# A change to a kernel

A Trainium2 kernel in Tile for eight cores. Each change is traced through the code before it is run; then its result is given, and at the end why.

## The reference

~~~python
import math
import jax, jax.numpy as jnp
from jax import lax
import numpy as np
D_MODEL = 2048
BATCH = 1
SEQ = 256
DEPTH = 1
EPS = 1e-6
CHUNK = 128
A_GROUPS = 8
A_WIDTH = 1024
A_GROUP_DIM = A_WIDTH // A_GROUPS
B_WIDTH = 1024
SHORT_CONV = 3
ATTN_HEADS = 8
ATTN_HEAD_DIM = 128
C_WIDTH = ATTN_HEADS * ATTN_HEAD_DIM
IDX_HEADS = 16
IDX_HEAD_DIM = 64
TOPK_MAX = 256
Q_BLOCK = 128
NUM_BUCKETS = 32
MAX_DISTANCE = 128
NEG_INF = -1e30
SECTION_SIZES = (
    A_WIDTH, A_WIDTH, A_WIDTH,
    B_WIDTH, B_WIDTH, B_WIDTH, B_WIDTH,
    C_WIDTH, C_WIDTH, C_WIDTH, C_WIDTH,
    IDX_HEADS * IDX_HEAD_DIM, IDX_HEAD_DIM, IDX_HEADS,
    D_MODEL, D_MODEL, D_MODEL,
)
IN_COLS = 18512
kernel_name = "hybrid_gated_sgu_shortconv_dsa"
def rmsnorm(x, g):
    xf = x.astype(jnp.float32)
    y = xf * lax.rsqrt(jnp.mean(xf * xf, axis=-1, keepdims=True) + EPS)
    return (y * g.astype(jnp.float32)).astype(x.dtype)
def t5_bucket(dist):
    n = jnp.maximum(dist, 0)
    max_exact = NUM_BUCKETS // 2
    nf = jnp.maximum(n, 1).astype(jnp.float32)
    large = max_exact + (jnp.log(nf / max_exact) / math.log(MAX_DISTANCE / max_exact)
                         * (NUM_BUCKETS - max_exact)).astype(jnp.int32)
    large = jnp.minimum(large, NUM_BUCKETS - 1)
    return jnp.where(n < max_exact, n, large)
def split_columns(p):
    outs = []
    off = 0
    for size in SECTION_SIZES:
        outs.append(p[..., off:off + size])
        off += size
    return outs
def spatial_gating(u, v, ws, bias):
    b_, L, _ = v.shape
    n_chunks = L // CHUNK
    mask = jnp.tril(jnp.ones((CHUNK, CHUNK), dtype=bool))
    ws = jnp.where(mask[None], ws, jnp.zeros_like(ws))
    v5 = v.reshape(b_, n_chunks, CHUNK, A_GROUPS, A_GROUP_DIM)
    mixed = jnp.einsum('gts,bnsgc->bntgc', ws, v5) + bias.T[None, None, :, :, None]
    return u * mixed.reshape(b_, L, A_WIDTH)
def short_gated_conv(gate_b, gate_c, x_in, conv_w):
    cx = gate_c * x_in
    conv = lax.conv_general_dilated(
        cx, conv_w[:, None, :].astype(cx.dtype), window_strides=(1,),
        padding=[(SHORT_CONV - 1, 0)], dimension_numbers=('NWC', 'WIO', 'NWC'),
        feature_group_count=B_WIDTH)
    return gate_b * conv
def dsa_attention(q, k, v, iq, ik, iw, rel_bias, topk):
    b_, L, _ = q.shape
    nb = L // Q_BLOCK
    qb_all = q.reshape(b_, nb, Q_BLOCK, ATTN_HEADS, ATTN_HEAD_DIM).swapaxes(0, 1)
    iq_all = iq.reshape(b_, nb, Q_BLOCK, IDX_HEADS, IDX_HEAD_DIM).swapaxes(0, 1)
    iw_all = (iw * (IDX_HEADS ** -0.5 * IDX_HEAD_DIM ** -0.5)).reshape(
        b_, nb, Q_BLOCK, IDX_HEADS).swapaxes(0, 1)
    k4 = k.reshape(b_, L, ATTN_HEADS, ATTN_HEAD_DIM)
    v4 = v.reshape(b_, L, ATTN_HEADS, ATTN_HEAD_DIM)
    key_pos = jnp.arange(L, dtype=jnp.int32)
    starts = jnp.arange(nb, dtype=jnp.int32) * Q_BLOCK
    scale = ATTN_HEAD_DIM ** -0.5
    gather = jax.vmap(lambda tb, ib: tb[ib])
    def block(args):
        qb, iqb, iwb, start = args
        qpos = start + jnp.arange(Q_BLOCK, dtype=jnp.int32)
        rel = jax.nn.relu(jnp.einsum('bqhd,bsd->bqsh', iqb, ik))
        score = jnp.einsum('bqsh,bqh->bqs', rel, iwb).astype(jnp.float32)
        causal = key_pos[None, None, :] <= qpos[None, :, None]
        score = jnp.where(causal, score, NEG_INF)
        _, idx = lax.top_k(score, topk)
        k_sel = gather(k4, idx)
        v_sel = gather(v4, idx)
        dist = qpos[None, :, None] - idx
        bias = rel_bias[t5_bucket(dist)].astype(jnp.float32)
        logits = jnp.einsum('bqhd,bqkhd->bqhk', qb, k_sel).astype(jnp.float32) * scale
        logits = logits + jnp.transpose(bias, (0, 1, 3, 2))
        logits = jnp.where((dist >= 0)[:, :, None, :], logits, NEG_INF)
        p = jax.nn.softmax(logits, axis=-1)
        return jnp.einsum('bqhk,bqkhd->bqhd', p.astype(v_sel.dtype), v_sel)
    out = lax.map(block, (qb_all, iq_all, iw_all, starts))
    return out.swapaxes(0, 1).reshape(b_, L, C_WIDTH)
def setup_float32(seed: int = 0) -> dict:
    key = jax.random.key(0)
    ks = jax.random.split(key, 14)
    f32 = jnp.float32
    nrm = lambda k, shape, s: jax.random.normal(k, shape, f32) * s
    return {
        "x": nrm(ks[0], (BATCH, SEQ, D_MODEL), 1.0),
        "norm_g": 1.0 + nrm(ks[1], (DEPTH, D_MODEL), 0.02),
        "w_in": nrm(ks[2], (DEPTH, D_MODEL, IN_COLS), D_MODEL ** -0.5),
        "a_ws": nrm(ks[3], (DEPTH, A_GROUPS, CHUNK, CHUNK), CHUNK ** -0.5),
        "a_b": 1.0 + nrm(ks[4], (DEPTH, A_GROUPS, CHUNK), 0.1),
        "b_conv": nrm(ks[5], (DEPTH, SHORT_CONV, B_WIDTH), SHORT_CONV ** -0.5),
        "p_a": nrm(ks[6], (DEPTH, A_WIDTH, D_MODEL), A_WIDTH ** -0.5),
        "p_b": nrm(ks[7], (DEPTH, B_WIDTH, D_MODEL), B_WIDTH ** -0.5),
        "p_c": nrm(ks[8], (DEPTH, C_WIDTH, D_MODEL), C_WIDTH ** -0.5),
        "w_o": nrm(ks[9], (DEPTH, D_MODEL, D_MODEL), D_MODEL ** -0.5),
        "rel_bias": nrm(ks[10], (NUM_BUCKETS, ATTN_HEADS), 0.5),
        "final_g": 1.0 + nrm(ks[11], (D_MODEL,), 0.02),
    }
def reference_float32(x, norm_g, w_in, a_ws, a_b, b_conv, p_a, p_b, p_c, w_o, rel_bias, final_g):
    L = x.shape[1]
    topk = min(TOPK_MAX, L // 4)
    for l in range(DEPTH):
        h = rmsnorm(x, norm_g[l])
        proj = jnp.einsum('bsd,de->bse', h, w_in[l])
        (a_u, a_v, a_z, b_bg, b_cg, b_x, b_z, c_q, c_k, c_v, c_z,
         i_q, i_k, i_w, g_a, g_b, g_c) = split_columns(proj)
        y_a = spatial_gating(a_u, a_v, a_ws[l], a_b[l]) * jax.nn.silu(a_z)
        y_b = short_gated_conv(b_bg, b_cg, b_x, b_conv[l]) * jax.nn.silu(b_z)
        y_c = dsa_attention(c_q, c_k, c_v, i_q, i_k, i_w, rel_bias, topk) * jax.nn.silu(c_z)
        m = (jax.nn.sigmoid(g_a) * (y_a @ p_a[l])
             + jax.nn.sigmoid(g_b) * (y_b @ p_b[l])
             + jax.nn.sigmoid(g_c) * (y_c @ p_c[l]))
        x = x + m @ w_o[l]
    return rmsnorm(x, final_g)
_drawn_inputs = setup_float32
def setup_float32(seed=0):
    import zlib
    import numpy as np
    out = dict(_drawn_inputs(seed))
    spreads = {}
    factors = {'norm_g': 3.01, 'final_g': 8.444, 'a_b': 5.079, 'rel_bias': 4.338}
    for name, (base, spread) in spreads.items():
        noise = np.random.default_rng([zlib.crc32(name.encode()), seed]).standard_normal(out[name].shape)
        drawn = base * np.exp(spread * noise) if base else spread * noise
        out[name] = __import__('jax').numpy.asarray(drawn.astype(out[name].dtype))
    for name, factor in factors.items():
        out[name] = (out[name] * factor).astype(out[name].dtype)
    return out
def setup_inputs():
    return {k: jnp.asarray(v).astype(jnp.bfloat16) for k, v in setup_float32(0).items()}
def reference(**inputs):
    out = reference_float32(**{k: v.astype(jnp.float32) for k, v in inputs.items()})
    return jax.tree.map(lambda v: v.astype(jnp.bfloat16), out)
~~~

## The kernel

This version passes the check below.

~~~python
import math
import ml_dtypes
import numpy as np
from concourse import bass, mybir
from concourse.libnrt import PhysicalAddress, get_dma_mask_from_physical, logical_to_physical_core_id
ALL = ("core_a", "core_b", "hbm")
BF = mybir.dt.bfloat16
F32 = mybir.dt.float32
ACT = mybir.ActivationFunctionType
ALU = mybir.AluOpType
AX = mybir.AxisListType
NEG = -1e30
GONE = -3e38
EVEN = (11264, 8192, 1024, 0, 2048, 6144)
ODD = (7168, 10240, 9216, 5120, 4096, 3072)
AHEAD = 10
GATES = (12368, 14416, 16464)
def input_shard_spec():
    return {
        "a_ws": (None, ALL, None, None),
        "a_b": (None, ALL, None),
        "b_conv": (None, None, ALL),
        "p_a": (None, None, ALL),
        "p_b": (None, None, ALL),
        "p_c": (None, None, ALL),
        "w_o": (None, None, ALL),
        "rel_bias": (None, ALL),
        "final_g": (ALL,),
    }
def bf(a):
    return np.ascontiguousarray(np.asarray(a, dtype=np.float32).astype(ml_dtypes.bfloat16))
def consts():
    p = np.arange(128)
    ident = np.eye(128)
    sel = np.zeros((16, 4, 128))
    for g in range(4):
        sel[4 * (p // 32) + g, g, p] = 1
    e = (p[:, None] % 32 == np.arange(32)[None, :]).astype(np.float32)
    tril = (np.arange(128)[None, :] <= p[:, None]).astype(np.float32)
    table = np.concatenate([e, tril], axis=1)
    n = 255 - np.arange(256)
    nf = np.maximum(n, 1).astype(np.float32)
    large = 16 + (np.log(nf / np.float32(16)) / np.float32(math.log(8.0)) * np.float32(16)).astype(np.int32)
    bucket = np.where(n < 16, n, np.minimum(large, 31))
    onehot = np.zeros((32, 256))
    onehot[bucket, np.arange(256)] = 1
    causal = np.where(np.arange(256)[None, :] <= np.arange(256)[:, None], 0.0, NEG)
    return bf(ident), bf(sel.reshape(16, 512)), bf(table), bf(onehot), bf(causal)
def send_pair(tc, cc, recv, src, dst):
    for arm in tc.SwitchCoreId([mybir.EngineType.Pool], n=128):
        base = arm.logical - arm.logical % 8
        me = arm.logical % 8
        phys = tuple(logical_to_physical_core_id(base + r, arm.node_id_4, trn_type="TRN2") for r in range(8))
        par = me & 1
        pa = PhysicalAddress.from_phys(phys[me ^ 1])
        m = get_dma_mask_from_physical(arm.pa.phys, phys[me ^ 1])
        cc.remote_dma_fused([bass.RemoteDMATransfer(dma_engine_mask=m, srcs=[src[:, 1 - par]], dsts=[bass.Dst(dst[:, par], rid=pa.rid, pnc=pa.pnc, write_sem=recv.sem)])])
    cc.wait_inc(recv, 16, acquire=[dst[:]])
class Stream:
    def __init__(self, nc, pool, sources):
        self.nc, self.pool, self.sources, self.tiles = nc, pool, sources, []
    def load(self, last):
        while len(self.tiles) <= min(last, len(self.sources) - 1):
            t = self.pool.tile([128, 4, 256], BF, name="w")
            self.nc.sync.dma_start(out=t[:], in_=self.sources[len(self.tiles)])
            self.tiles.append(t)
    def get(self, i):
        self.load(i + AHEAD)
        return self.tiles[i]
def send_first(tc, cc, recv, src, dst):
    for arm in tc.SwitchCoreId([mybir.EngineType.Pool], n=128):
        base = arm.logical - arm.logical % 8
        me = arm.logical % 8
        first = logical_to_physical_core_id(base, arm.node_id_4, trn_type="TRN2")
        pa = PhysicalAddress.from_phys(first)
        m = get_dma_mask_from_physical(arm.pa.phys, first)
        cc.remote_dma_fused([bass.RemoteDMATransfer(dma_engine_mask=m, srcs=[src[:, 0:130]], dsts=[bass.Dst(dst[:, me, 0:130], rid=pa.rid, pnc=pa.pnc, write_sem=recv.sem)])])
        if me == 0:
            cc.wait_inc(recv, 96, acquire=[dst[:]])
def kernel(tc, ins, outs):
    nc = tc.nc
    x, out = ins["x"][0], outs[0][0]
    w_in = ins["w_in"][0].rearrange("(k p) c -> p k c", p=128)
    ident_np, sel_np, table_np, onehot_np, causal_np = consts()
    sel_d = nc.inline_tensor(sel_np, name="sel_d")
    ident_d = nc.inline_tensor(ident_np, name="ident_d")
    table_d = nc.inline_tensor(table_np, name="table_d")
    onehot_d = nc.inline_tensor(onehot_np, name="onehot_d")
    causal_d = nc.inline_tensor(causal_np, name="causal_d")
    scratch = nc.dram_tensor("bias_rows", [128, 512], BF)
    with tc.sbuf_pool(name="sb", bufs=1) as sb, tc.sbuf_pool(name="wp", bufs=12) as wp, \
            tc.psum_pool(name="acc", bufs=3) as acc, tc.psum_pool(name="trp", bufs=2) as trp, tc.psum_pool(name="att", bufs=3) as att:
        def T(shape, dt, name):
            return sb.tile(shape, dt, name=name)
        rik = T([64, 8, 32], BF, "rik")
        rq = T([128, 8, 2, 32], BF, "rq")
        r1 = T([128, 2, 3, 256], BF, "r1")
        r2 = T([128, 2, 2, 256], BF, "r2")
        r3 = T([128, 2, 1, 256], BF, "r3")
        rk = T([80, 8, 32], F32, "rk")
        rmask = T([32, 8, 256], BF, "rmask")
        yall = [T([128, 8, 256], BF, f"yall{i}") for i in range(3)]
        mall = [T([128, 8, 128], BF, f"mall{i}") for i in range(4)]
        fin = [T([128, 8, 132], F32, f"fin{i}") for i in range(2)]
        g1 = T([128, 2, 3, 256], BF, "g1")
        g2 = T([128, 2, 2, 256], BF, "g2")
        g3 = T([128, 2, 1, 256], BF, "g3")
        wi_own = T([128, 2, 80], BF, "wi_own")
        xn = T([128, 4, 2, 512], BF, "xn")
        def load_x(eng, b):
            eng.dma_start(out=xn[:, b], in_=x[:, 512 * b:512 * b + 512].rearrange("(h p) c -> p h c", p=128))
        ident_t = T([128, 128], BF, "ident")
        ident = ident_t[:]
        rows = T([16, 128], BF, "rows")
        rows3 = T([3, 128], BF, "rows3")
        load_x(nc.sync, 0)
        load_x(nc.scalar, 1)
        nc.sync.dma_start(out=rows[:], in_=ins["norm_g"][0].rearrange("(k p) -> k p", p=128))
        load_x(nc.scalar, 2)
        nc.gpsimd.memset(ident, 0.0)
        nc.gpsimd.affine_select(out=ident, in_=ident, pattern=[[-1, 128]], compare_op=ALU.not_equal, fill=1.0, base=0, channel_multiplier=1)
        zeros = T([128, 512], BF, "zeros")
        nc.vector.memset(zeros[:], 0.0)
        frow = T([128, 512], BF, "frow")
        nc.vector.memset(frow[:, 256:512], NEG)
        warm = T([128, 8], F32, "warm")
        nc.vector.memset(warm[:], 0.0)
        nc.scalar.activation(out=warm[:, 0:1], in_=warm[:, 1:2], func=ACT.Tanh)
        pid = nc.sync.partition_id()
        par = pid % 2
        def pair_cols(j):
            return EVEN[j] + 128 * pid + par * (ODD[j] - EVEN[j] - 128)
        pieces = []
        for col in [pair_cols(j) for j in range(6)] + [g + 256 * pid for g in GATES]:
            pieces += [w_in[:, 4 * b:4 * b + 4, bass.ds(col, 256)] for b in range(4)]
        for name in ("p_a", "p_b", "p_c"):
            v = ins[name][0].rearrange("(r p) c -> p r c", p=128)
            pieces += [v[:, 4 * b:4 * b + 4, :] for b in range(2)]
        v = ins["w_o"][0].rearrange("(r p) c -> p r c", p=128)
        pieces += [v[:, 4 * b:4 * b + 4, :] for b in range(4)]
        st_ = Stream(nc, wp, pieces)
        st_.load(0)
        load_x(nc.sync, 3)
        st_.load(4)
        rb = T([32, 1], BF, "rb")
        nc.sync.dma_start(out=rb[:], in_=ins["rel_bias"][:, :])
        onehot = T([32, 256], BF, "onehot")
        nc.sync.dma_start(out=onehot[:], in_=onehot_d[:])
        st_.load(5)
        nc.sync.dma_start(out=wi_own[:], in_=w_in[:, bass.ds(2 * pid, 2), 12288:12368])
        st_.load(9)
        table = T([128, 160], BF, "table")
        eye32, tril = table[:, 0:32], table[:, 32:160]
        sel = T([80, 4, 128], BF, "sel")
        for i in range(2):
            nc.vector.memset(fin[i][:], 0.0)
        causal = T([32, 256], BF, "causal")
        ws = T([128, 128], BF, "ws")
        ab = T([128, 128], BF, "ab")
        with tc.manual_schedule(), tc.collective(replica_groups=[list(range(8))], shared_outs=[t[:] for t in (rik, rq, r1, r2, r3, rk, rmask, *yall, *mall, *fin)], sems=13) as cc:
            s = cc.sems
            def gather(dst, src, sem):
                cc.remote_dma_broadcast_einops(dst, src, remote_sem=sem, repeat="R p f -> S p R f")
                cc.wait_inc(sem, 16, acquire=[dst])
            ppid = nc.gpsimd.partition_id()
            apar = nc.scalar.partition_id() % 2
            vpar = nc.vector.partition_id() % 2
            idle = att.tile([128, 512], F32, name="at")
            for i in range(5):
                nc.tensor.matmul(idle[:], lhsT=zeros[:, 0:128], rhs=zeros[:], start=True, stop=True)
            ones = T([128, 128], BF, "ones")
            nc.gpsimd.memset(ones[:], 1.0)
            mhalf = T([128, 2], F32, "mhalf")
            nc.gpsimd.memset(mhalf[:], -0.5)
            eps = T([128, 1], F32, "eps")
            nc.gpsimd.memset(eps[:], 1e-6)
            xT = T([128, 16, 256], BF, "xT")
            ss = T([128, 2, 4], F32, "ss")
            junk = T([128, 512], BF, "junk")
            junk2 = T([128, 512], BF, "junk2")
            ps0 = acc.tile([128, 2, 256], F32, name="ps")
            def transposes(b):
                pool, name = ((trp, "tp"), (att, "at"))[b % 2]
                tiles = [pool.tile([128, 4, 256], BF, name=name) for _ in range(2)]
                for kk in range(4):
                    for h in range(2):
                        nc.tensor.transpose(tiles[kk % 2][:, kk // 2, 128 * h:128 * h + 128], xn[:, b, h, 128 * kk:128 * kk + 128], ident)
                return tiles
            def scaled(b, tiles):
                for kk in range(4):
                    k = 4 * b + kk
                    if kk % 2:
                        nc.scalar.activation(out=xT[:, k, :], in_=tiles[1][:, kk // 2, :], func=ACT.Copy, scale=gcol[:, k:k + 1])
                    else:
                        nc.vector.tensor_scalar(out=xT[:, k, :], in0=tiles[0][:, kk // 2, :], scalar1=gcol[:, k:k + 1], scalar2=None, op0=ALU.mult)
            def squares(b):
                nc.scalar.activation(out=junk[:], in_=xn[:, b, 0, :], func=ACT.Square, accum_out=ss[:, 0, b:b + 1])
                nc.vector.scalar_tensor_tensor(out=junk2[:], in0=xn[:, b, 1, :], scalar=1.0, in1=xn[:, b, 1, :], op0=ALU.mult, op1=ALU.mult, accum_out=ss[:, 1, b:b + 1])
            def part(ps, base, b):
                w = st_.get(base + b)
                for kk in range(4):
                    k = 4 * b + kk
                    for h in range(2):
                        nc.tensor.matmul(ps[:, h, :], lhsT=w[:, kk, 128 * h:128 * h + 128], rhs=xT[:, k, :], start=k == 0 and h == 0, stop=k == 15 and h == 1)
            t0 = transposes(0)
            gp = att.tile([128, 4, 256], BF, name="at")
            nc.tensor.transpose(gp[:, 0, 0:16], rows[0:16, :], ident[0:16, 0:16])
            gcol = T([128, 16], F32, "gcol")
            nc.vector.tensor_copy(out=gcol[:], in_=gp[:, 0, 0:16])
            scaled(0, t0)
            scaled(1, transposes(1))
            squares(0)
            scaled(2, transposes(2))
            squares(1)
            part(ps0, 0, 0)
            scaled(3, transposes(3))
            squares(2)
            squares(3)
            for b in range(1, 4):
                part(ps0, 0, b)
            s2 = T([128, 2], F32, "s2")
            nc.vector.tensor_reduce(out=s2[:], in_=ss[:], axis=AX.X, op=ALU.add)
            nc.vector.tensor_scalar(out=s2[:], in0=s2[:], scalar1=1.0 / 2048, scalar2=1e-6, op0=ALU.mult, op1=ALU.add)
            rstd = T([128, 2], F32, "rstd")
            nc.gpsimd.tensor_tensor(out=rstd[:], in0=s2[:], in1=mhalf[:], op=ALU.pow)
            xk = T([128, 2, 256], BF, "xk")
            nc.gpsimd.tensor_copy(out=xk[:], in_=xT[:, bass.ds(ppid * 2, 2), :])
            xown = T([128, 2, 256], BF, "xown")
            nc.gpsimd.tensor_copy(out=xown[:], in_=xn[:, bass.ds(ppid // 2, 1), :, bass.ds((ppid % 2) * 256, 256)].rearrange("p o h c -> p (o h) c"))
            nc.sync.dma_start(out=causal[:], in_=causal_d[bass.ds(pid * 32, 32), :])
            nc.sync.dma_start(out=table[:], in_=table_d[:])
            nc.sync.dma_start(out=sel[64:80].rearrange("p g c -> p (g c)"), in_=sel_d[:])
            nc.sync.dma_start(out=ws[:], in_=ins["a_ws"][0, 0])
            ps1 = acc.tile([128, 2, 256], F32, name="ps")
            part(ps1, 4, 0)
            part(ps1, 4, 1)
            diag = T([128, 2, 2, 128], BF, "diag")
            rbw = T([32, 128], BF, "rbw")
            nc.vector.tensor_copy(out=rbw[:], in_=rb[:].to_broadcast([32, 128]))
            rhi = T([128, 2], BF, "rhi")
            nc.vector.tensor_copy(out=rhi[:], in_=rstd[:])
            rlo = T([128, 2], F32, "rlo")
            nc.vector.tensor_tensor(out=rlo[:], in0=rstd[:], in1=rhi[:], op=ALU.subtract)
            rp = att.tile([128, 512], F32, name="at")
            for part_, v in enumerate((rstd, rlo)):
                for h in range(2):
                    nc.vector.tensor_scalar(out=diag[:, part_, h, :], in0=ident, scalar1=v[:, h:h + 1], scalar2=None, op0=ALU.mult)
                nc.tensor.matmul(rp[:, 0:256], lhsT=ones[:], rhs=diag[:, part_].rearrange("p h q -> p (h q)"), start=part_ == 0, stop=part_ == 1)
            rbc = T([128, 256], F32, "rbc")
            nc.scalar.activation(out=rbc[:], in_=rp[:, 0:256], func=ACT.Copy)
            rbc2 = rbc[:].unsqueeze(1).to_broadcast([128, 2, 256])
            def evac(dst, ps):
                nc.vector.tensor_tensor(out=dst, in0=ps, in1=rbc2, op=ALU.mult)
            evac(g1[:, :, 0, :], ps0[:])
            cc.remote_dma_broadcast_einops(rq[:], g1[:, :, 0, :], remote_sem=s[1], rearrange="R p h (S q) -> S p R h q")
            nc.sync.dma_start(out=rows3[:], in_=ins["b_conv"][0])
            nc.sync.dma_start(out=ab[:], in_=ins["a_b"][0].to_broadcast([128, 128]))
            kp = att.tile([128, 512], F32, name="at")
            for k in range(2):
                nc.tensor.matmul(kp[0:80, 0:256], lhsT=wi_own[:, k, :], rhs=xk[:, k, :], start=k == 0, stop=k == 1)
            kpart = T([80, 256], F32, "kpart")
            nc.scalar.activation(out=kpart[:], in_=kp[0:80, 0:256], func=ACT.Copy)
            cc.remote_dma_broadcast_einops(rk[:], kpart[:], remote_sem=s[1], rearrange="R p (S q) -> S p R q")
            cc.wait_inc(s[1], 32, acquire=[rk[:], rq[:]])
            part(ps1, 4, 2)
            fp = att.tile([128, 512], F32, name="at")
            nc.tensor.matmul(fp[:, 0:256], lhsT=rbw[:], rhs=onehot[:], start=True, stop=True)
            nc.scalar.activation(out=frow[:, 0:256], in_=fp[:, 0:256], func=ACT.Copy)
            nc.scalar.dma_start(out=scratch[:, :], in_=frow[:])
            part(ps1, 4, 3)
            evac(g1[:, :, 1, :], ps1[:])
            def section(base):
                ps = acc.tile([128, 2, 256], F32, name="ps")
                for b in range(4):
                    part(ps, base, b)
                return ps
            ps2 = acc.tile([128, 2, 256], F32, name="ps")
            def part2(b):
                w = st_.get(8 + b)
                for kk in range(4):
                    k = 4 * b + kk
                    for t in range(2):
                        nc.tensor.matmul(ps2[:, t, :], lhsT=xT[:, k, 128 * t:128 * t + 128], rhs=w[:, kk, :], start=k == 0 and t == 0, stop=k == 15 and t == 1)
            part2(0)
            part2(1)
            iko = T([64, 32], BF, "iko")
            iwT = T([80, 32], BF, "iwT")
            with nc.allow_low_precision(reason="the sums of eight float32 terms are rounded once"):
                nc.vector.tensor_reduce(out=iko[:], in_=rk[0:64].rearrange("p r q -> p q r"), axis=AX.X, op=ALU.add)
                nc.vector.tensor_reduce(out=iwT[64:80, :], in_=rk[64:80].rearrange("p r q -> p q r"), axis=AX.X, op=ALU.add)
            gather(rik[:], iko[:], s[0])
            wsm = T([128, 128], BF, "wsm")
            nc.vector.tensor_tensor(out=wsm[:], in0=ws[:], in1=tril, op=ALU.mult)
            part2(2)
            wps = att.tile([128, 4, 128], F32, name="at")
            for g in range(4):
                nc.tensor.matmul(wps[:, 0, 32 * g:32 * g + 32], lhsT=sel[64:80, g, :], rhs=iwT[64:80, :], start=g == 0, stop=g == 3)
            dg = T([128, 4, 32], BF, "dg")
            nc.vector.tensor_tensor(out=dg[:], in0=wps[:, 0, :].rearrange("p (g q) -> p g q", g=4), in1=eye32.unsqueeze(1).to_broadcast([128, 4, 32]), op=ALU.mult)
            part2(3)
            for t in range(2):
                nc.scalar.activation(out=g1[:, :, 2, 128 * t:128 * t + 128], in_=ps2[:, t, :].rearrange("p (h c) -> p h c", h=2), func=ACT.Copy, scale=rstd[:, t:t + 1])
            nc.scalar.activation(out=r1[:, bass.ds(apar, 1)], in_=g1[:, bass.ds(apar, 1)], func=ACT.Copy)
            send_pair(tc, cc, s[2], g1, r1)
            bias = T([128, 2, 256], BF, "bias")
            ikT = T([128, 256], BF, "ikT")
            for t in range(2):
                nc.vector.tensor_tensor(out=ikT[64 * t:64 * t + 64, :], in0=rik[:].rearrange("p r f -> p (r f)"), in1=rbc[0:64, :], op=ALU.mult)
            iq = T([128, 2, 4, 32], BF, "iq")
            nc.vector.tensor_copy(out=iq[:], in_=rq[:, 0:8:2].rearrange("p r h q -> p h r q"))
            relu = T([128, 4, 256], BF, "relu")
            ps3 = acc.tile([128, 2, 256], F32, name="ps")
            part(ps3, 12, 0)
            for t in range(2):
                rs = att.tile([128, 512], F32, name="at")
                for h in range(2):
                    nc.tensor.matmul(rs[:, 256 * h:256 * h + 256], lhsT=iq[64 * t:64 * t + 64, h].rearrange("p r q -> p (r q)"), rhs=ikT[64 * t:64 * t + 64, :], start=True, stop=True)
                nc.scalar.activation(out=relu[:, t::2, :], in_=rs[:].rearrange("p (a b) -> p a b", a=2), func=ACT.Relu)
            part(ps3, 12, 1)
            sp = att.tile([128, 512], F32, name="at")
            for g in range(4):
                nc.tensor.matmul(sp[0:32, 0:256], lhsT=dg[:, g, :], rhs=relu[:, g, :], start=g == 0, stop=g == 3)
            score = T([32, 256], F32, "score")
            nc.vector.tensor_tensor(out=score[:], in0=sp[0:32, 0:256], in1=causal[:], op=ALU.add)
            part(ps3, 12, 2)
            tp = trp.tile([128, 4, 256], BF, name="tp")
            nc.tensor.transpose(tp[:, 0, 0:128], wsm[:], ident)
            nc.tensor.transpose(tp[:, 1, 0:3], rows3[:], ident[0:3, 0:3])
            taps = T([128, 3], F32, "taps")
            nc.scalar.activation(out=taps[:], in_=tp[:, 1, 0:3], func=ACT.Copy)
            wsT = T([128, 128], BF, "wsT")
            nc.scalar.activation(out=wsT[:], in_=tp[:, 0, 0:128], func=ACT.Copy)
            part(ps3, 12, 3)
            for h in range(2):
                nc.sync.dma_start(out=bias[:, h, :], in_=bass.AP(scratch, 255 - 128 * h, [[511, 128], [1, 256]]))
            top = T([32, 8], F32, "top")
            for i in range(8):
                nc.vector.max(out=top[:], in_=score[:])
                nc.vector.match_replace(out=score[:], in_to_replace=top[:], in_values=score[:], imm_value=GONE)
                if i == 4:
                    evac(g2[:, :, 0, :], ps3[:])
            mask = T([32, 256], BF, "mask")
            nc.vector.tensor_scalar(out=mask[:], in0=score[:], scalar1=-2e38, scalar2=NEG, op0=ALU.is_gt, op1=ALU.mult)
            gather(rmask[:], mask[:], s[4])
            qT, kT, cz, cv, av = r1[:, 1, 0, :], r1[:, 0, 1, :], r1[:, 1, 1, :], r1[:, 1, 2, :], r1[:, 0, 2, :]
            sps = att.tile([128, 512], F32, name="at")
            nc.tensor.matmul(sps[:, 0:128], lhsT=qT[:, 0:128], rhs=kT[:, 0:128], start=True, stop=True)
            nc.tensor.matmul(sps[:, 128:384], lhsT=qT[:, 128:256], rhs=kT, start=True, stop=True)
            mp = att.tile([128, 512], F32, name="at")
            for n in range(2):
                nc.tensor.matmul(mp[:, 128 * n:128 * n + 128], lhsT=av[:, 128 * n:128 * n + 128], rhs=wsT[:], start=True, stop=True)
            def silu2(z, name):
                t = T([128, 256], BF, "t" + name)
                nc.scalar.activation(out=t[:], in_=z, func=ACT.Tanh, scale=0.5)
                o = T([128, 256], BF, "s" + name)
                nc.vector.scalar_tensor_tensor(out=o[:], in0=t[:], scalar=1.0, in1=z, op0=ALU.add, op1=ALU.mult)
                return o
            sz = silu2(cz, "c")
            mix = T([128, 2, 128], F32, "mix")
            nc.vector.tensor_tensor(out=mix[:], in0=mp[:, 0:256].rearrange("p (n t) -> p n t", n=2), in1=ab[:].unsqueeze(1).to_broadcast([128, 2, 128]), op=ALU.add)
            ps4 = section(16)
            evac(g2[:, :, 1, :], ps4[:])
            nc.vector.tensor_copy(out=r2[:, bass.ds(vpar, 1)], in_=g2[:, bass.ds(vpar, 1)])
            send_pair(tc, cc, s[3], g2, r2)
            au, az, bx, bcg = r2[:, 0, 0, :], r2[:, 0, 1, :], r2[:, 1, 0, :], r2[:, 1, 1, :]
            bz, bbg = r3[:, 0, 0, :], r3[:, 1, 0, :]
            ps5 = section(20)
            for a in range(4):
                nc.vector.tensor_tensor(out=bias[32 * a:32 * a + 32], in0=bias[32 * a:32 * a + 32], in1=rmask[:, a::4, :], op=ALU.add)
            lg = T([128, 384], F32, "lg")
            nmx = T([128, 2], F32, "nmx")
            sm = T([128, 2], F32, "sm")
            pr = T([128, 384], BF, "pr")
            pn = T([128, 384], BF, "pn")
            HALVES = ((0, 128), (128, 256))
            for h, (lo, n) in enumerate(HALVES):
                nc.vector.scalar_tensor_tensor(out=lg[:, lo:lo + n], in0=sps[:, lo:lo + n], scalar=128 ** -0.5, in1=bias[:, h, 0:n], op0=ALU.mult, op1=ALU.add)
                nc.vector.tensor_reduce(out=nmx[:, h:h + 1], in_=lg[:, lo:lo + n], axis=AX.X, op=ALU.max, negate=True)
                nc.scalar.activation(out=pr[:, lo:lo + n], in_=lg[:, lo:lo + n], func=ACT.Exp, bias=nmx[:, h:h + 1], accum_out=sm[:, h:h + 1])
            evac(g3[:, :, 0, :], ps5[:])
            nc.vector.tensor_copy(out=r3[:, bass.ds(vpar, 1)], in_=g3[:, bass.ds(vpar, 1)])
            send_pair(tc, cc, s[6], g3, r3)
            nc.vector.reciprocal(out=sm[:], in_=sm[:])
            for h, (lo, n) in enumerate(HALVES):
                nc.vector.tensor_scalar(out=pn[:, lo:lo + n], in0=pr[:, lo:lo + n], scalar1=sm[:, h:h + 1], scalar2=None, op0=ALU.mult)
            sa = silu2(az, "a")
            nc.vector.tensor_tensor(out=sa[:], in0=sa[:], in1=au, op=ALU.mult)
            ya = T([128, 256], BF, "ya")
            nc.vector.tensor_tensor(out=ya[:], in0=mix[:].rearrange("p n t -> p (n t)"), in1=sa[:], op=ALU.mult)
            cc.remote_dma_broadcast_einops(yall[0][:], ya[:], remote_sem=s[5], repeat="R p f -> S p R f")
            tg = [None] * 3
            def gate(i, ps):
                gf = T([128, 2, 256], F32, f"gf{i}")
                evac(gf[:], ps[:])
                tg[i] = T([128, 2, 256], BF, f"tg{i}")
                nc.scalar.activation(out=tg[i][:], in_=gf[:], func=ACT.Tanh, scale=0.5)
            psg = section(24)
            psh = acc.tile([128, 2, 256], F32, name="ps")
            part(psh, 28, 0)
            part(psh, 28, 1)
            tp = trp.tile([128, 4, 256], BF, name="tp")
            tpf = tp[:].rearrange("p a b -> p (a b)")
            for i in range(3):
                nc.tensor.transpose(tpf[:, 128 * i:128 * i + 128], pn[:, 128 * i:128 * i + 128], ident)
            part(psh, 28, 2)
            pT = T([128, 384], BF, "pT")
            nc.vector.tensor_copy(out=pT[:], in_=tpf[:, 0:384])
            op = att.tile([128, 512], F32, name="at")
            nc.tensor.matmul(op[:, 0:128], lhsT=cv[:, 0:128], rhs=pT[:, 0:128], start=True, stop=True)
            nc.tensor.matmul(op[:, 128:256], lhsT=cv[:, 0:128], rhs=pT[:, 128:256], start=True, stop=False)
            nc.tensor.matmul(op[:, 128:256], lhsT=cv[:, 128:256], rhs=pT[:, 256:384], start=False, stop=True)
            cx = T([128, 258], F32, "cx")
            nc.vector.memset(cx[:, 0:2], 0.0)
            nc.vector.tensor_tensor(out=cx[:, 2:258], in0=bcg, in1=bx, op=ALU.mult)
            cv1 = T([128, 256], F32, "cv1")
            nc.scalar.activation(out=cv1[:], in_=cx[:, 0:256], func=ACT.Copy, scale=taps[:, 0:1])
            for i in (1, 2):
                nc.vector.scalar_tensor_tensor(out=cv1[:], in0=cx[:, i:i + 256], scalar=taps[:, i:i + 1], in1=cv1[:], op0=ALU.mult, op1=ALU.add)
            sb_ = silu2(bz, "b")
            nc.vector.tensor_tensor(out=sb_[:], in0=sb_[:], in1=bbg, op=ALU.mult)
            yb = T([128, 256], BF, "yb")
            nc.vector.tensor_tensor(out=yb[:], in0=cv1[:], in1=sb_[:], op=ALU.mult)
            cc.remote_dma_broadcast_einops(yall[1][:], yb[:], remote_sem=s[5], repeat="R p f -> S p R f")
            cc.wait_inc(s[5], 32, acquire=[yall[0][:], yall[1][:]])
            yc = T([128, 256], BF, "yc")
            nc.vector.tensor_tensor(out=yc[:], in0=op[:, 0:256], in1=sz[:], op=ALU.mult)
            gather(yall[2][:], yc[:], s[12])
            gate(0, psg)
            part(psh, 28, 3)
            gate(1, psh)
            gate(2, section(32))
            nc.scalar.activation(out=warm[:, 2:3], in_=tg[2][:, 0, 0:1], func=ACT.Sqrt, scale=0.0, bias=eps[:])
            x4 = T([128, 256], BF, "x4")
            nc.gpsimd.tensor_scalar(out=x4[:], in0=xown[:, 1, :], scalar1=4.0, scalar2=None, op0=ALU.mult)
            fg = T([128, 256], BF, "fg")
            nc.sync.dma_start(out=fg[:], in_=ins["final_g"][:].unsqueeze(0).to_broadcast([128, 256]))
            for h in range(2):
                tok = slice(128 * h, 128 * h + 128)
                for t in range(2):
                    terms = []
                    for n, i in enumerate((0, 1, 2)):
                        ps = acc.tile([128, 2, 256], F32, name="ps")
                        for r in range(8):
                            w = st_.get(36 + 2 * n + r // 4)
                            nc.tensor.matmul(ps[:, 0, 0:128], lhsT=w[:, r % 4, 128 * t:128 * t + 128], rhs=yall[i][:, r, tok], start=r == 0, stop=r == 7)
                        term = T([128, 128], F32, f"term{h}{t}{i}")
                        nc.vector.scalar_tensor_tensor(out=term[:], in0=tg[i][:, t, tok], scalar=1.0, in1=ps[:, 0, 0:128], op0=ALU.add, op1=ALU.mult)
                        terms.append(term)
                        if n == 1:
                            nc.vector.tensor_tensor(out=terms[0][:], in0=terms[0][:], in1=terms[1][:], op=ALU.add)
                    mT = T([128, 128], BF, f"mT{h}{t}")
                    nc.vector.tensor_tensor(out=mT[:], in0=terms[0][:], in1=terms[2][:], op=ALU.add)
                    recv = s[8 + t] if h else s[7]
                    cc.remote_dma_broadcast_einops(mall[2 * h + t][:], mT[:], remote_sem=recv, repeat="R p f -> S p R f")
                    if h:
                        cc.wait_inc(recv, 16, acquire=[mall[2 + t][:]])
                    elif t:
                        cc.wait_inc(recv, 32, acquire=[mall[0][:], mall[1][:]])
            for h in range(2):
                msg = T([128, 132], F32, f"msg{h}")
                body = msg[:, 0:128].bitcast(BF)
                for c in (slice(0, 128), slice(128, 256)):
                    po = acc.tile([128, 2, 256], F32, name="ps")
                    pc = po[:, 0, c]
                    if h:
                        nc.tensor.matmul(pc, lhsT=ident, rhs=x4[:, c], start=True, stop=False)
                    for t in range(2):
                        for r in range(8):
                            w = st_.get(42 + r // 2).rearrange("p (r t) c -> p r t c", t=2)
                            nc.tensor.matmul(pc, lhsT=mall[2 * h + t][:, r, :], rhs=w[:, r % 2, t, c], start=h == 0 and t == 0 and r == 0, stop=t == 1 and r == 7)
                    i = 128 + c.start // 128
                    if h:
                        nc.scalar.activation(out=junk[:, c], in_=pc, func=ACT.Square, scale=0.25, accum_out=msg[:, i:i + 1])
                        nc.vector.scalar_tensor_tensor(out=body[:, c], in0=pc, scalar=0.25, in1=fg[:, c], op0=ALU.mult, op1=ALU.mult)
                    else:
                        res = T([128, 128], F32, f"res{i}")
                        nc.vector.scalar_tensor_tensor(out=res[:], in0=pc, scalar=0.25, in1=xown[:, 0, c], op0=ALU.mult, op1=ALU.add)
                        nc.scalar.activation(out=junk[:, c], in_=res[:], func=ACT.Square, accum_out=msg[:, i:i + 1])
                        nc.vector.tensor_tensor(out=body[:, c], in0=res[:], in1=fg[:, c], op=ALU.mult)
                send_first(tc, cc, s[10 + h], msg, fin[h])
            for h in range(2):
                st = T([128, 1], F32, f"st{h}")
                nc.vector.tensor_reduce(out=st[:], in_=fin[h][:, :, 128:130], axis=AX.XY, op=ALU.add)
                nc.scalar.activation(out=st[:], in_=st[:], func=ACT.Sqrt, scale=1.0 / 2048, bias=eps[:])
                nc.vector.reciprocal(out=st[:], in_=st[:])
                o = T([128, 8, 256], BF, f"o{h}")
                for lo, hi in ((0, 2), (2, 4), (4, 8)):
                    nc.vector.tensor_scalar(out=o[:, lo:hi], in0=fin[h][:, lo:hi, 0:128].bitcast(BF), scalar1=st[:], scalar2=None, op0=ALU.mult)
                    nc.sync.dma_start(out=out[128 * h:128 * h + 128, 256 * lo:256 * hi], in_=o[:, lo:hi, :].rearrange("p r f -> p (r f)"))
~~~

## The check

Each version is built for the chip and then run in the instruction-level simulator with its race detector on. The run must end, and the outputs must be finite and agree with the reference within bounds. A version can fail by a data race, a semaphore race, a deadlock, NaN or inf, wrong values, a read of memory that it has not written, or a refusal by the build. The simulator fills memory that was never written with NaN and refuses most reads of bytes that still belong to an earlier tile. Tile gives a tile its slot at its first write; tiles of one tag take their slots in the order in which the code first writes them, while other ready work may be reordered; a deadlock over slots is found when the kernel is built. The race detector takes semaphore waits and drains, with what follows from them, as order. Queue order serves between TensorE's matmuls and transposes, except in the row-tile case below; on another engine it does not order a compute instruction's write after an earlier compute instruction's read, whatever the distance. It also counts as data races, when nothing orders them, two engines on one PSUM bank and 32-partition quadrant, reads included; two matmuls from different row tiles of one tiling mode into one bank and quadrant; and two Pool instructions in which different Q7 cores both read or both write the same 16 partitions, the cores being counted from each operand's start partition. A wait on an engine's compute instruction covers its earlier compute instructions. Most reads of SBUF or PSUM bytes last written under another tensor's name are refused, padding included.

## Change 1, to the kernel above

~~~diff
--- before.py
+++ after.py
@@ -57,12 +57,17 @@
         cc.remote_dma_fused([bass.RemoteDMATransfer(dma_engine_mask=m, srcs=[src[:, 1 - par]], dsts=[bass.Dst(dst[:, par], rid=pa.rid, pnc=pa.pnc, write_sem=recv.sem)])])
     cc.wait_inc(recv, 16, acquire=[dst[:]])
 class Stream:
-    def __init__(self, nc, pool, sources):
+    def __init__(self, nc, pool, whole, sources):
+        self.whole = whole
         self.nc, self.pool, self.sources, self.tiles = nc, pool, sources, []
     def load(self, last):
         while len(self.tiles) <= min(last, len(self.sources) - 1):
-            t = self.pool.tile([128, 4, 256], BF, name="w")
-            self.nc.sync.dma_start(out=t[:], in_=self.sources[len(self.tiles)])
+            src = self.sources[len(self.tiles)]
+            if src.shape[1] == 4:
+                t = self.pool.tile([128, 4, 256], BF, name="w")
+            else:
+                t = self.whole.tile([128, 8, 256], BF, name=f"v{len(self.tiles)}")
+            self.nc.sync.dma_start(out=t[:], in_=src)
             self.tiles.append(t)
     def get(self, i):
         self.load(i + AHEAD)
@@ -135,10 +140,10 @@
             pieces += [w_in[:, 4 * b:4 * b + 4, bass.ds(col, 256)] for b in range(4)]
         for name in ("p_a", "p_b", "p_c"):
             v = ins[name][0].rearrange("(r p) c -> p r c", p=128)
-            pieces += [v[:, 4 * b:4 * b + 4, :] for b in range(2)]
+            pieces.append(v)
         v = ins["w_o"][0].rearrange("(r p) c -> p r c", p=128)
-        pieces += [v[:, 4 * b:4 * b + 4, :] for b in range(4)]
-        st_ = Stream(nc, wp, pieces)
+        pieces += [v[:, 8 * b:8 * b + 8, :] for b in range(2)]
+        st_ = Stream(nc, wp, sb, pieces)
         st_.load(0)
         load_x(nc.sync, 3)
         st_.load(4)
@@ -331,8 +336,7 @@
             wsT = T([128, 128], BF, "wsT")
             nc.scalar.activation(out=wsT[:], in_=tp[:, 0, 0:128], func=ACT.Copy)
             part(ps3, 12, 3)
-            for h in range(2):
-                nc.sync.dma_start(out=bias[:, h, :], in_=bass.AP(scratch, 255 - 128 * h, [[511, 128], [1, 256]]))
+            nc.sync.dma_start(out=bias[:], in_=bass.AP(scratch, 127, [[511, 128], [128, 2], [1, 256]]))
             top = T([32, 8], F32, "top")
             for i in range(8):
                 nc.vector.max(out=top[:], in_=score[:])
@@ -374,7 +378,7 @@
             pn = T([128, 384], BF, "pn")
             HALVES = ((0, 128), (128, 256))
             for h, (lo, n) in enumerate(HALVES):
-                nc.vector.scalar_tensor_tensor(out=lg[:, lo:lo + n], in0=sps[:, lo:lo + n], scalar=128 ** -0.5, in1=bias[:, h, 0:n], op0=ALU.mult, op1=ALU.add)
+                nc.vector.scalar_tensor_tensor(out=lg[:, lo:lo + n], in0=sps[:, lo:lo + n], scalar=128 ** -0.5, in1=bias[:, 1 - h, 0:n], op0=ALU.mult, op1=ALU.add)
                 nc.vector.tensor_reduce(out=nmx[:, h:h + 1], in_=lg[:, lo:lo + n], axis=AX.X, op=ALU.max, negate=True)
                 nc.scalar.activation(out=pr[:, lo:lo + n], in_=lg[:, lo:lo + n], func=ACT.Exp, bias=nmx[:, h:h + 1], accum_out=sm[:, h:h + 1])
             evac(g3[:, :, 0, :], ps5[:])
@@ -441,8 +445,8 @@
                     for n, i in enumerate((0, 1, 2)):
                         ps = acc.tile([128, 2, 256], F32, name="ps")
                         for r in range(8):
-                            w = st_.get(36 + 2 * n + r // 4)
-                            nc.tensor.matmul(ps[:, 0, 0:128], lhsT=w[:, r % 4, 128 * t:128 * t + 128], rhs=yall[i][:, r, tok], start=r == 0, stop=r == 7)
+                            w = st_.get(36 + n)
+                            nc.tensor.matmul(ps[:, 0, 0:128], lhsT=w[:, r, 128 * t:128 * t + 128], rhs=yall[i][:, r, tok], start=r == 0, stop=r == 7)
                         term = T([128, 128], F32, f"term{h}{t}{i}")
                         nc.vector.scalar_tensor_tensor(out=term[:], in0=tg[i][:, t, tok], scalar=1.0, in1=ps[:, 0, 0:128], op0=ALU.add, op1=ALU.mult)
                         terms.append(term)
@@ -466,8 +470,8 @@
                         nc.tensor.matmul(pc, lhsT=ident, rhs=x4[:, c], start=True, stop=False)
                     for t in range(2):
                         for r in range(8):
-                            w = st_.get(42 + r // 2).rearrange("p (r t) c -> p r t c", t=2)
-                            nc.tensor.matmul(pc, lhsT=mall[2 * h + t][:, r, :], rhs=w[:, r % 2, t, c], start=h == 0 and t == 0 and r == 0, stop=t == 1 and r == 7)
+                            w = st_.get(39 + r // 4)[:].rearrange("p (r t) c -> p r t c", t=2)
+                            nc.tensor.matmul(pc, lhsT=mall[2 * h + t][:, r, :], rhs=w[:, r % 4, t, c], start=h == 0 and t == 0 and r == 0, stop=t == 1 and r == 7)
                     i = 128 + c.start // 128
                     if h:
                         nc.scalar.activation(out=junk[:, c], in_=pc, func=ACT.Square, scale=0.25, accum_out=msg[:, i:i + 1])
~~~

### Trace

1. The diff, in order.
 - `Stream.__init__` takes `whole` (the `sb` pool). `load` picks a `[128, 4, 256]` tile of tag `w`, or a `[128, 8, 256]` tile named `v{n}` from `sb`, by `src.shape[1]`.
 - The piece list: p_a, p_b, p_c become one piece each, and w_o two pieces of eight row blocks.
 - The bias load becomes one DMA: offset 127, pattern `[[511, 128], [128, 2], [1, 256]]`, into all of `bias`.
 - The logits read `bias[:, 1 - h, 0:n]` instead of `bias[:, h, 0:n]`.
 - The projection loop reads `st_.get(36 + n)` and `w[:, r, ...]`.
 - The output loop reads `st_.get(39 + r // 4)[:]` and `w[:, r % 4, t, c]`.
 No semaphore, PSUM tile or PSUM tag changes.

2. Piece numbering. Six pair sections and three gates give 9 * 4 = 36 pieces, indices 0 to 35. The p matrices take 36, 37, 38 and w_o takes 39, 40, so 41 in all. `min(last, len(self.sources) - 1)` caps the load at 40. Does the shape test choose correctly? The w_in pieces have shape [128, 4, 256]. p_a has 1024 rows, so `(r p)` gives r = 8. w_o has 2048 rows, r = 16, cut as 0:8 and 8:16. Each source matches its tile.

3. Slots of tag `w`. Tiles 0 to 35 share 12 slots. The first call `get(0)` loads 0 to 10. `get(12)` loads up to 22, and tile 22 reuses the slot of tile 10, whose matmuls are traced earlier. `get(25)` loads 35, the last of the tag, in the slot of tile 23. `get(26)` loads 36 into a fresh `v36`. Could a large tile block the small ones or the reverse? The names `v36` to `v40` are distinct, so each has its own storage in `sb` and no release is awaited. The tag `w` therefore has fewer tenants than before, and no new wait cycle appears.

4. Space. Five large tiles take 5 * 4096 = 20480 bytes per partition. The pool `wp` takes 12 * 2048 = 24576. The tiles made before the collective come to about 62 KB: yall 12288, fin 8448, mall 8192, xn 8192, rmask 4096, and the r and g buffers 12288 among them. The later ones come to about 62 KB: xT 8192, o 8192, gf 6144, terms 6144, tg 3072 and smaller ones. The total is near 170 KB with padding still to add, against about 208 KiB usable per partition, which the Trainium skill states for this chip under SBUF. The margin is tens of KiB, so space is not the fault.

5. Projection indices. Formerly p row block r came from piece `36 + 2 * n + r // 4`, slice `r % 4`, which is block 4 * (r // 4) + r % 4 = r. Now it is slice r of piece 36 + n. For n = 0, r = 0 both give block 0 of p_a; for n = 1, r = 5 both give block 5 of p_b; for n = 2, r = 7 both give block 7 of p_c. Equal.

6. Output indices. Formerly block = 4 * (r // 2) + 2 * (r % 2) + t = 2r + t. Now it is 8 * (r // 4) + 2 * (r % 4) + t = 2r + t. At r = 0, t = 0: block 0. At r = 5, t = 1: piece 40, local 3, block 11. At r = 7, t = 1: piece 40, local 7, block 15. Equal. The operands stay bf16 SBUF slices of 128 partitions, legal for a matmul.

7. The bias DMA. The source's last element is 127 + 127 * 511 + 128 + 255 = 65407, under 128 * 512 = 65536, so it stays inside `scratch`. The destination has partitions in dim 0, then [2, 256], which writes every byte of `bias`. Is any element of the destination named twice? No; the rows overlap only in the source. Its source bytes come from `nc.scalar.dma_start(out=scratch[:, :], in_=frow[:])`, which wrote all 512 columns of 128 rows; the dependency on `scratch` stands as for the two former DMAs.

8. Contents of `bias`. Slot j holds `scratch` from 127 + 128 * j. Formerly slot h held 255 - 128 * h: slot 0 from 255, slot 1 from 127. Now slot 0 starts at 127, the values for queries 128 to 255, and slot 1 at 255, for queries 0 to 127. The two halves are swapped. Check at j = 0, p = 0, key s = 128: frow index 127 + 128 = 255, distance 0, right for query 128.

9. Who else touches `bias` by slot? The logits follow the swap: for h = 0 they read slot 1, for h = 1 slot 0. Between the load and that read there is a further line, absent from the diff: `nc.vector.tensor_tensor(out=bias[32 * a:32 * a + 32], in0=bias[32 * a:32 * a + 32], in1=rmask[:, a::4, :], op=ALU.add)`.

10. Does that line follow the swap too? `rmask` is `[32, 8, 256]`; block r is filled by core r, whose `causal` rows are `bass.ds(pid * 32, 32)`, so block r masks queries 32r to 32r + 31. `a::4` gives blocks a and a + 4, in that order. For a = 0: slot 0 of partitions 0 to 31 receives block 0 (queries 0 to 31), and slot 1 receives block 4 (queries 128 to 159). For a = 3: slot 0 receives block 3, slot 1 block 7. Slot 0 now holds the position bias of queries 128 to 255, so the top-64 masks land on the opposite half.

11. Effect. For h = 0, query p uses its own position bias with the selection of query 128 + p. Query 0 has only key 0 within its causal range; if query 128 did not select key 0, that logit is about -1e30, tied with future keys that query 128 did select, and the row averages those future values. For h = 1, query 128 + p uses the selection of query p. For p of 64 or more that selection holds 64 keys at or below p; none of keys 128 and up is kept, so the query's recent keys vanish.

12. Could this give NaN? The sums reach -2e30, which bf16 and float32 hold. `nmx` is the negated row maximum, so the largest exponent argument is about 0, the sum is at least near 1, and `reciprocal` is finite. The values stay finite.

13. Would it be hidden by tolerance? The selection is wrong in nearly every query row, `rel_bias` is enlarged by 4.338, so weights are sharp, and `yc` enters one of three gated terms of every output. The error is broad rather than a rounding difference.

14. Weighing. The piece regrouping, slots, space and DMA bounds all hold. No write or read lost a wait. The certain fault is in the values: the swap of the halves reaches the load and the logits but not the mask addition. It holds on every schedule, and nothing met earlier stops the run. The forecast is a run that ends with finite output disagreeing with the reference.

Verdict before the run: it gives wrong values (chance of passing: 4 in 100).

### Result

The version gave wrong values.

~~~text
AssertionError: relative error 1.020302e-01 > 2e-2
assert 0.10203016478046892 < 0.02
~~~

## Trying a fix

Steps 9 and 10 of the trace found this fault: the line adding `rmask[:, a::4, :]` into `bias` still pairs slot 0 with queries 0 to 127. The relative error 1.020302e-01 against 2e-2 is the comparison with the reference failing on finite values. The repair must hand each slot the block of its own half.

~~~diff
--- before.py
+++ after.py
@@ -371,5 +371,7 @@
             ps5 = section(20)
             for a in range(4):
-                nc.vector.tensor_tensor(out=bias[32 * a:32 * a + 32], in0=bias[32 * a:32 * a + 32], in1=rmask[:, a::4, :], op=ALU.add)
+                for j in range(2):
+                    r = a + 4 * (1 - j)
+                    nc.vector.tensor_tensor(out=bias[32 * a:32 * a + 32, j, :], in0=bias[32 * a:32 * a + 32, j, :], in1=rmask[:, r, :], op=ALU.add)
             lg = T([128, 384], F32, "lg")
             nmx = T([128, 2], F32, "nmx")
~~~

Slot 0 now receives blocks 4 to 7 and slot 1 blocks 0 to 3, matching the loaded bias and the `1 - h` read. The eight additions write disjoint parts of `bias`, use the same operand partitions as before, and add no tile or semaphore. The remaining risk is a second fault hidden behind the values, such as the space of the five large tiles, but the run already ended with finite output, so that risk is small. Chance of passing: 95 in 100.

The patched version passed the check.

The run confirms that pairing slot j with `rmask` block `a + 4 * (1 - j)` restores the values; the patched version was not run on a chip. The patch cures the fault and keeps the single bias DMA and the regrouped weight pieces. It gives up only the combined form of the addition: four instructions become eight over the same bytes. Reversing the slice of `rmask` inside the former addition would be another place to mend, untested here.

## Why change 1 failed

The deciding rule comes from the code: every access that picks a half of `bias`, whether by index or through the order of a slice, must share one slot order. Before the change, the load put half h in slot h, the same order in which `a::4` yields blocks `a` and `a + 4`, so the unchanged addition was right. A chip would compute the same wrong sums, since this is arithmetic and no ordering is involved; not run there.

The trace in hindsight. Step 10 decided it: it tested the unchanged mask addition against the swapped slots. Step 3 is false in "The first call `get(0)` loads 0 to 10": `st_.load(9)` had already loaded tiles 0 to 9, so that call adds only tile 10. The later counts hold: `get(12)` reaches 22, `get(25)` reaches 35, `get(26)` reaches 36. The result settles the doubts of steps 12 and 13: no NaN is reported, and the error is about five times the bound. The patched version passed with the large tiles, the new piece indices and the single bias DMA in place, which bears out steps 4 to 7 for that version.

To carry over. When a merged load reverses the order of halves in a buffer, list every reader and writer of those halves between the load and the last use, including unchanged lines that take the whole buffer and pair its halves by position with another operand, as the addition did with `rmask[:, a::4, :]`.
